# A change to a kernel

A Trainium2 kernel in Tile for eight cores. Each change is traced through the code before it is run; then its result is given, and at the end why.

## The inputs

From the reference program:

~~~python
D_MODEL = 1024
BATCH = 1
SEQ = 1024
DEPTH = 1
HEAD_DIM = 64
N_Q_HEADS = 8
N_KV_HEADS = 2
Q_PER_KV = N_Q_HEADS // N_KV_HEADS
ATTN_WIDTH = N_Q_HEADS * HEAD_DIM
KV_WIDTH = N_KV_HEADS * HEAD_DIM
WINDOW = 128
BLOCK = 128
N_BUCKETS = 32
MAX_DISTANCE = 128
SSM_HEAD_DIM = 64
SSM_HEADS = 8
SSM_GROUPS = 2
HEADS_PER_GROUP = SSM_HEADS // SSM_GROUPS
SSM_WIDTH = SSM_HEADS * SSM_HEAD_DIM
D_STATE = 128
CONV_K = 4
CHUNK = 128
XBC_WIDTH = SSM_WIDTH + 2 * SSM_GROUPS * D_STATE
MIX_WIDTH = ATTN_WIDTH + SSM_WIDTH
IN_WIDTH = ATTN_WIDTH + 2 * KV_WIDTH + SSM_WIDTH + XBC_WIDTH + SSM_HEADS
D_FF = -(-8 * D_MODEL // (3 * 256)) * 256
EPS = 1e-6
kernel_name = "hymba_swa_sink_ssd_adaln_block"
_first_inputs = setup_float32
_narrow_inputs = setup_float32
~~~

The reference program's inputs, by name, type and shape, before any split over the cores:

~~~text
x: bfloat16 [1, 1024, 1024]
c: bfloat16 [1, 1024]
ada_w: bfloat16 [1, 1024, 6144]
ada_b: bfloat16 [1, 6144]
norm1: bfloat16 [1, 1024]
w_in: bfloat16 [1, 1024, 2312]
conv_w: bfloat16 [1, 4, 1024]
conv_b: bfloat16 [1, 1024]
dt_bias: bfloat16 [1, 8]
A_log: bfloat16 [1, 8]
D_skip: bfloat16 [1, 8]
sinks: bfloat16 [1, 8]
attn_out_norm: bfloat16 [1, 512]
ssm_out_norm: bfloat16 [1, 512]
w_o: bfloat16 [1, 1024, 1024]
norm2: bfloat16 [1, 1024]
w_gate_up: bfloat16 [1, 1024, 5632]
w_down: bfloat16 [1, 2816, 1024]
rel_bias: bfloat16 [32, 8]
final_norm: bfloat16 [1024]
~~~

## The kernel

This version passes the check below. Parts that the changes do not touch are left out, as marked.

~~~python
from contextlib import ExitStack
import ml_dtypes
import numpy as np
from concourse import bass, mybir
from concourse.libnrt import (
    TRN2_NUM_CORES_PER_NODE as NODE,
    PhysicalAddress,
    get_dma_mask_from_physical,
    logical_to_physical_core_id,
)
I32 = mybir.dt.int32
BF, F16, F32 = mybir.dt.bfloat16, mybir.dt.float16, mybir.dt.float32
F = mybir.ActivationFunctionType
A = mybir.AluOpType
AX = mybir.AxisListType.X
EPS = 1e-6
NEG = -1.0e30
ALL8 = ("core_a", "core_b", "hbm")
def input_shard_spec():
    return {
        "c": (None, ALL8),
        "ada_w": (None, ALL8, None),
# ... lines 23 to 25 left out
        "sinks": (None, "hbm"),
        "rel_bias": (None, "hbm"),
        "attn_out_norm": (None, "hbm"),
        "ssm_out_norm": (None, "hbm"),
        "w_down": (None, "hbm", None),
    }
def _bucket(dist):
    n = np.maximum(dist, 0)
    large = 16 + (np.log(np.maximum(n, 1) / 16) / np.log(128 / 16) * 16).astype(np.int32)
    return np.where(n < 16, n, np.minimum(large, 31)).astype(np.int32)
def _consts():
    bf = ml_dtypes.bfloat16
    mats = np.zeros((128, 896), np.float32)
    i = np.arange(128)
    mats[:, 0:128] = np.eye(128)
    mats[:, 512:640] = i[:, None] <= i[None, :]
    mats[i, 640 + 127 - i] = 1.0
    mats[:, 768:896] = i[:, None] > i[None, :]
    j = np.arange(384)
    dist = 255 - j
    ok = (dist >= 0) & (dist < 128)
    b = _bucket(dist)
    mats[b[ok], 128 + j[ok]] = 1.0
    mats[32, 128 + j[~ok]] = NEG
    flags = np.zeros((8, 128, 16), np.float32)
    for r in range(8):
        p = r // 2
        row = np.zeros(16, np.float32)
        row[0] = NEG if p == 0 else 0.0
        row[1] = 0.0 if p == 0 else 1.0
        for q in range(3):
            row[2 + q] = 1.0 if q < p else 0.0
            row[5 + q] = 0.0 if q < p else 1.0
        row[8 + 2 * p] = row[9 + 2 * p] = 1.0
        flags[r] = row
    blk = np.zeros((8, 2, 4, 128), np.float32)
    for n in range(8):
        blk[n, n // 4, n % 4] = 1.0
    return mats.astype(bf), flags, blk.reshape(8, 1024).astype(bf)
def _phys(lg, n4):
    return logical_to_physical_core_id(lg, n4, trn_type="TRN2")
def _arms(tc, engines):
    for arm in tc.SwitchCoreId(engines, n=4 * NODE):
        n4 = arm.node_id_4 & 1
        r = arm.logical % 8
        base = arm.logical % NODE - r
        me = arm.pa.phys
        def route(rank, base=base, n4=n4, me=me):
            to = _phys(base + rank, n4)
            pa = PhysicalAddress.from_phys(to)
            return dict(pid=pa.pnc, routing_id=pa.rid, dma_engine_mask=get_dma_mask_from_physical(me, to))
        def incoming(rank, base=base, n4=n4, me=me):
            return bin(get_dma_mask_from_physical(_phys(base + rank, n4), me)).count("1")
        yield r, route, incoming
def kernel(tc, ins, outs):
    nc = tc.nc
    V, S, G, T = nc.vector, nc.scalar, nc.gpsimd, nc.tensor
    mats_np, flags_np, blk_np = _consts()
    mats_d = nc.inline_tensor(mats_np, name="mats_const")
    flags_d = nc.inline_tensor(flags_np, name="flags_const")
    blk_d = nc.inline_tensor(blk_np, name="blk_const")
    out = outs[0]
    ins = {k: v[:] for k, v in ins.items()}
    EXPLN, TANH, SILU = "natural_log_exp_and_others", "exp_and_others", "silu_and_others"
    ET = mybir.EngineType
    es = ExitStack()
    with es:
# ... lines 93 to 95 left out
        dp = es.enter_context(tc.tile_pool(name="dp", bufs=1, space=bass.MemoryType.DRAM))
        def ps(shape, dt=F32, name="ps"):
            return pp.tile(shape, dt, name=name, tag="b")
        def ct(shape, dt, name, tag=None):
            return cp.tile(shape, dt, name=name, tag=tag or name)
        def after(a, *bs):
            for b in bs:
                tc.add_manual_dep(
                    a.ins,
                    b.ins.name,
                    mybir.DependencyInfo(mybir.DependencyClass.Sync, mybir.DependencyReason.DATA),
                    reason="order",
                )
# ... lines 109 to 122 left out
        )
        es.enter_context(tc.manual_schedule(engines={ET.PE, ET.Activation, ET.DVE, ET.Pool}))
        sems = list(cc.sems)
        sem = sems.pop
        ada = ct([128, 6144], BF, "ada")
        c_in = ct([128, 1], BF, "c_in")
        mats = ct([128, 896], BF, "mats")
        row = lambda ap, n: ap.rearrange("o (r f) -> (o r) f", r=n)
        nc.scalar.dma_start(out=c_in[:], in_=ins["c"].rearrange("o (p f) -> p (o f)", f=1))
        G.dma_start(out=ada[:, 1024:2048], in_=ins["ada_w"][0, :, 1024:2048])
        queue = [nc.sync.dma_start(out=ada[:, 0:1024], in_=ins["ada_w"][0, :, 0:1024])]
        def ld(dst, src, depth=2, gate=None):
            d = nc.sync.dma_start(out=dst, in_=src)
            if len(queue) >= depth:
                after(d, queue[-depth])
            if gate is not None:
                after(d, gate)
            queue.append(d)
        pid = nc.sync.partition_id()
        par = pid % 2
        p0 = pid // 2
        gpar = nc.gpsimd.partition_id() % 2
        vpar = nc.vector.partition_id() % 2
        relb = ct([33, 4], BF, "relb")
        V.memset(relb[:], 1.0)
        S.preload_act_table_set(EXPLN)
        xt = ct([128, 3, 1024], BF, "xt")
        ld(xt[:, 1, :], ins["x"][0, bass.ds(p0 * 256, 128), :], 8)
        ld(xt[:, 2, :], ins["x"][0, bass.ds(p0 * 256 + 128, 128), :], 8)
        ld(xt[:, 0, :], ins["x"][0, bass.ds((p0 * 256 + 896) % 1024, 128), :], 8)
        nc.scalar.dma_start(out=relb[0:32, :], in_=ins["rel_bias"])
        ld(mats[:, 0:512], mats_d[:, 0:512], 8)
        prA = ct([64, 128], BF, "prA")
        nc.scalar.dma_start(out=prA[0:48, :], in_=row(ins["ada_b"], 48))
        nc.scalar.dma_start(out=prA[48:56, :], in_=row(ins["norm1"], 8))
        nc.scalar.dma_start(out=prA[56:64, :], in_=row(ins["norm2"], 8))
        prB = ct([20, 128], BF, "prB")
        cwx = ins["conv_w"][0, :, bass.ds(gpar * 256, 256)].rearrange("k (u f) -> k u f", u=2)
        G.dma_start(out=prB[0:8, :], in_=cwx)
        cwb = ins["conv_w"][0].rearrange("k (s f) -> k s f", f=256)[:, 2:4, bass.ds(gpar * 128, 128)]
        G.dma_start(out=prB[8:16, :], in_=cwb)
        G.dma_start(out=prB[16:18, :], in_=row(ins["attn_out_norm"], 2))
        G.dma_start(out=prB[18:20, :], in_=row(ins["ssm_out_norm"], 2))
        ident = mats[:, 0:128]
        onehot = mats[0:33, 128:512]
        triu = mats[:, 512:640]
        anti = mats[:, 640:768]
        slow = mats[:, 768:896]
        kz = ct([128, 2, 384], F16, "kz")
        V.memset(kz[:], 0.0)
        eps = ct([128, 1], F32, "eps")
        V.memset(eps[:], EPS)
        ones1 = ct([1, 128], BF, "ones1")
        V.memset(ones1[:], 1.0)
        ones16 = ct([1, 256], F16, "ones16")
        V.memset(ones16[:], 1.0)
        onesf = ct([128, 128], F32, "onesf")
        V.memset(onesf[:], 1.0)
        def rstd(dst, ms):
            n = ms.shape[-1]
            l = wk.tile([128, 4], F32, name="lnr")
            S.activation(l[:, 0:n], ms, F.Ln, bias=eps[:])
            S.activation(dst, l[:, 0:n], F.Exp, scale=-0.5)
        def rstd_v(dst, ms):
            n = ms.shape[-1]
            m = wk.tile([128, 6], F32, name="nrm")
            w, y, t = m[:, 0:n], m[:, 2 : 2 + n], m[:, 4 : 4 + n]
            V.tensor_scalar(w, ms, EPS, None, A.add)
            V.tensor_scalar(t.bitcast(I32), w.bitcast(I32), 1, None, A.arith_shift_right)
            V.tensor_scalar(y.bitcast(I32), t.bitcast(I32), -1, 0x5F3759DF, A.mult, A.add)
            for o in (y, dst):
                V.tensor_tensor(t, y, y, A.mult)
                V.tensor_tensor(t, t, w, A.mult)
                V.tensor_scalar(t, t, -0.5, 1.5, A.mult, A.add)
                V.tensor_tensor(o, y, t, A.mult)
        ce = ct([128, 1], F32, "ce")
        cond = ct([128, 1], F16, "cond")
        S.activation(ce[:], c_in[:], F.Exp, scale=-1.0)
        V.tensor_scalar(ce[:], ce[:], 1.0, None, A.add)
        V.reciprocal(ce[:], ce[:])
        V.tensor_tensor(cond[:], ce[:], c_in[:], A.mult)
        kzf = kz[:].rearrange("p e f -> p (e f)")
        def warm(n):
            p_ = ps([128, 512], name="warm")
            for _ in range(n):
                T.matmul(p_[:], kzf[:, 0:128], kzf[:, 0:512], start=True, stop=True)
        warm(3)
        pm = ps([128, 16], name="pm")
        for j in range(16):
            T.matmul(pm[:, j : j + 1], ada[:, j * 128 : j * 128 + 128], cond[:], start=True, stop=True)
        warm(5)
        m1 = ct([128, 16], F32, "m1")
        m1_ready = V.tensor_copy(m1[:], pm[:])
        s_ = sem()
        n1 = cc.remote_dma_broadcast_einops(ag1[:], m1[:], remote_sem=s_, repeat="R p f -> S p R f")
        cc.wait_inc(s_, n1, acquire=[ag1[:]])
        win = ins["w_in"][0].rearrange("(k p) c -> p k c", p=128)
        wx = ct([128, 8, 512], BF, "wx")
        wq = ct([128, 8, 384], BF, "wq")
        wv = ct([128, 8, 64], BF, "wv")
        wz = ct([128, 8, 260], BF, "wz")
        ld(wq[:, :, 256:320], win[:, :, bass.ds(par * 64 + 512, 64)], 8, gate=m1_ready)
        ld(wq[:, :, 320:384], win[:, :, bass.ds(par * 64 + 512, 64)], 4)
        ld(wq[:, :, 0:256], win[:, :, bass.ds(par * 256, 256)], 4)
        ld(mats[:, 512:896], mats_d[:, 512:896], 4)
        flags = ct([128, 16], F32, "flags")
        ld(flags[:], flags_d[bass.ds(pid, 1), :, :].rearrange("o p f -> (o p) f"), 5)
        ld(wz[:, :, 256:260], win[:, :, bass.ds(par * 4 + 2304, 4)], 5)
        ld(wx[:, :, 0:256], win[:, :, bass.ds(par * 256 + 1280, 256)], 4)
        ld(wx[:, :, 256:384], win[:, :, bass.ds(par * 128 + 1792, 128)], 3)
        ld(wx[:, :, 384:512], win[:, :, bass.ds(par * 128 + 2048, 128)], 3)
        ld(ada[:, 2048:4096], ins["ada_w"][0, :, 2048:4096], 3)
        ld(wv[:], win[:, :, bass.ds(par * 64 + 640, 64)], 3)
        ld(ada[:, 4096:6144], ins["ada_w"][0, :, 4096:6144], 3)
        ld(wz[:, :, 0:256], win[:, :, bass.ds(par * 256 + 768, 256)], 3)
        blk = ct([8, 2, 512], BF, "blk")
        ld(blk[:].rearrange("p h f -> p (h f)"), blk_d[:, :], 3)
        wo = ct([128, 4, 1024], BF, "wo")
        wov = ins["w_o"][0]
        ld(wo[:, 2:4, :], wov[bass.ds(par * 256 + 512, 256), :].rearrange("(t p) d -> p t d", p=128))
        ld(wo[:, 0:2, :], wov[bass.ds(par * 256, 256), :].rearrange("(t p) d -> p t d", p=128))
        wgu_in = ins["w_gate_up"][0].rearrange("(k p) c -> p k c", p=128)
        wg = ct([128, 8, 1408], BF, "wg")
        wu = ct([128, 8, 1408], BF, "wu")
        chunks = [(o, 256) for o in range(0, 1280, 256)] + [(1280, 128)]
        for o, n in chunks:
            ld(wg[:, :, o : o + n], wgu_in[:, :, bass.ds(par * 1408 + o, n)])
            ld(wu[:, :, o : o + n], wgu_in[:, :, bass.ds(par * 1408 + 2816 + o, n)])
        wd = ct([128, 11, 1024], BF, "wd")
        wdv = ins["w_down"][0].rearrange("(t p) d -> p t d", p=128)
        for o, n in ((0, 2), (2, 2), (4, 2), (6, 2), (8, 2), (10, 1)):
            ld(wd[:, o : o + n, :], wdv[:, o : o + n, :])
        fnb = ct([128, 1024], BF, "fnb")
        fn_ap = ins["final_norm"]
        ld(fnb[:], bass.AP(tensor=fn_ap.tensor, offset=fn_ap.offset, ap=[[0, 128], [1, 1024]]))
        hrow = ct([1, 16], BF, "hrow")
        for n, nm in enumerate(("dt_bias", "A_log", "D_skip", "sinks")):
            G.dma_start(out=hrow[:, 4 * n : 4 * n + 4], in_=ins[nm])
        pf = ps([4, 384], name="pf")
        T.matmul(pf[:], relb[:], onehot, start=True, stop=True)
        ptp = ps([128, 64], BF, "ptp")
        T.transpose(ptp[:], prA[:], mats[0:64, 0:64])
        ptb = ps([128, 20], BF, "ptb")
        T.transpose(ptb[:], prB[:], mats[0:20, 0:20])
        warm(3)
        sq = ct([128, 1024], BF, "sq")
        sqv = ct([128, 1024], BF, "sqv", "diag")
        ss = ct([128, 4], F32, "ss")
        rs = ct([128, 3], F32, "rs")
        def square_v(dst, src, acc):
            V.tensor_tensor_reduce(dst, src, src, 1.0 / 1024, 0.0, A.mult, A.add, acc)
        S.activation(sq[:], xt[:, 1, :], F.Square, scale=1.0 / 32, accum_out=ss[:, 1:2])
        square_v(sqv[:], xt[:, 2, :], ss[:, 2:3])
        S.activation(sq[:, 0:512], xt[:, 0, 0:512], F.Square, scale=1.0 / 32, accum_out=ss[:, 0:1])
        square_v(sqv[:, 0:512], xt[:, 0, 512:1024], ss[:, 3:4])
        V.tensor_tensor(ss[:, 0:1], ss[:, 0:1], ss[:, 3:4], A.add)
        fb = ct([4, 384], BF, "fb")
        V.tensor_copy(fb[:], pf[:])
        fdr = dp.tile([4, 384], BF, name="fdr")
        G.dma_start(out=fdr[:], in_=fb[:])
        rstd(rs[:], ss[:, 0:3])
        dgx = ct([128, 3, 128], F16, "dgx")
        for t in (1, 2, 0):
            V.tensor_scalar(dgx[:, t, :], ident, rs[:, t : t + 1], None, A.mult)
        pc = ct([128, 64], F32, "pc")
        V.tensor_copy(pc[:], ptp[:])
        bias = ct([128, 4, 256], BF, "bias")
        fd = fdr[:]
        win_ap = bass.AP(tensor=fd.tensor, offset=fd.offset, ap=[[1, 128], [384, 4], [1, 256]])
        G.dma_start(out=bias[:], in_=win_ap)
        cbr = ct([1, 512], BF, "cbr")
        G.dma_start(out=cbr[:, 0:256], in_=ins["conv_b"][:, bass.ds(gpar * 256, 256)])
        cbv = ins["conv_b"].rearrange("o (s f) -> o s f", f=256)
        G.dma_start(
            out=cbr[:, 256:512].rearrange("o (s f) -> o s f", s=2), in_=cbv[:, 2:4, bass.ds(gpar * 128, 128)]
        )
        id16 = ct([128, 128], F16, "id16")
        triuf = ct([128, 128], F32, "triuf")
        G.tensor_copy(id16[:], ident)
        G.tensor_copy(triuf[:], triu)
        mod = ct([128, 48], F32, "mod")
        a1 = ct([128, 8], F32, "a1")
        hT = ct([128, 8, 384], F16, "hT")
        pxt = []
        for k in range(8):
            p_ = ps([128, 384], name="pxt")
            for t in (1, 2, 0):
                o = t * 128
                T.matmul(p_[:, o : o + 128], xt[:, t, k * 128 : k * 128 + 128], dgx[:, t, :], start=True, stop=True)
            pxt.append(p_)
        V.tensor_reduce(mod[:, 0:16], ag1[:].rearrange("p r j -> p j r"), AX, A.add)
        V.tensor_tensor(mod[:, 0:16], mod[:, 0:16], pc[:, 0:16], A.add)
        V.scalar_tensor_tensor(a1[:], mod[:, 8:16], 1.0, pc[:, 48:56], A.add, A.mult)
        for k in range(8):
            if k % 2 == 0:
                V.tensor_scalar(hT[:, k, :], pxt[k][:], a1[:, k : k + 1], mod[:, k : k + 1], A.mult, A.add)
            else:
                S.activation(hT[:, k, :], pxt[k][:], F.Identity, bias=mod[:, k : k + 1], scale=a1[:, k : k + 1])
        pcb = ct([128, 20], F32, "pcb")
        V.tensor_copy(pcb[:], ptb[:])
        V.tensor_scalar(pcb[:, 18:20], pcb[:, 18:20], 0.5, None, A.mult)
        diag = ct([128, 16, 128], BF, "diag")
        def taps(u, e=V):
            for k in range(4):
                c_ = 2 * k + u if u < 2 else 6 + 2 * k + u
                e.tensor_scalar(diag[:, 4 * k + u, :], ident, pcb[:, c_ : c_ + 1], 0.5, A.mult, A.mult)
        def b2(ap):
            return ap.unsqueeze(1).to_broadcast([128, 2, 4])
        def jr(ap):
            return ap.rearrange("p (j r) -> p j r", r=4)
        def b64(ap, n=4):
            return ap.unsqueeze(2).to_broadcast([128, n, 64])
        def hv(ap):
            return ap.rearrange("p (r d) -> p r d", d=64)
        qT = ct([128, 2, 256], F16, "qT")
        pk = ps([128, 384], name="pk")
        for k in range(8):
            T.matmul(pk[:], wq[:, k, 256:384], hT[:, k, :], start=k == 0, stop=k == 7)
        def qproj(j):
            pq = [ps([128, 128], name="pq") for _ in range(2)]
            for u in range(2):
                for k in range(8):
                    T.matmul(
                        pq[u][:],
                        wq[:, k, u * 128 : u * 128 + 128],
                        hT[:, k, 128 + j * 128 : 256 + j * 128],
                        start=k == 0,
                        stop=k == 7,
                    )
                S.activation(qT[:, u, j * 128 : j * 128 + 128], pq[u][:], F.Copy, scale=0.125)
        taps(0)
        V.tensor_copy(kz[0:64, 0, :], pk[0:64, :])
        V.tensor_copy(kz[64:128, 1, :], pk[64:128, :])
        qproj(0)
        bias0 = ct([128, 4, 128], BF, "bias0")
        V.tensor_scalar(bias0[:], bias[:, :, 0:128], flags[:, 0:1], None, A.add)
        phb = ps([128, 16], name="phb")
        T.matmul(phb[:], ones1[:], hrow[:], start=True, stop=True)
        hb = ct([128, 16], F32, "hb")
        V.tensor_copy(hb[:], phb[:])
        dtb, alg, dsk, snk = (hb[:, 4 * n : 4 * n + 4] for n in range(4))
        pdt = ps([128, 8], name="pdt")
        for j in range(2):
            for k in range(8):
                T.matmul(
                    pdt[:, 4 * j : 4 * j + 4],
                    hT[:, k, 128 + j * 128 : 256 + j * 128],
                    wz[:, k, 256:260],
                    start=k == 0,
# ... lines 372 to 379 left out
        S.activation(ax[:], ax[:], F.Exp, scale=-1.0)
        S.activation(ax[:], ax[:], F.Ln, bias=1.0)
        S.preload_act_table_set(TANH)
        cb16 = ct([1, 512], F16, "cb16")
        V.tensor_scalar(cb16[:], cbr[:], 0.5, None, A.mult)
        dt_ = ct([128, 8], F32, "dt_")
        V.scalar_tensor_tensor(dt_[:], dtr[:], 0.0, ax[:], A.max, A.add)
        dtA = ct([128, 8], F32, "dtA")
        V.scalar_tensor_tensor(jr(dtA[:]), jr(dt_[:]), -1.0, b2(ea[:]), A.mult, A.mult)
        lts_t = ct([128, 2, 4, 128], F32, "lts")
        def decay_ops(j):
            for r in range(4):
                G.tensor_scalar(lts_t[:, j, r, :], slow, dtA[:, 4 * j + r : 4 * j + r + 1], None, A.mult)
        xbT = ct([128, 4, 264], F16, "xbT")
        def xproj(u, e):
            px = ps([128, 259], name="px")
            for k in range(8):
                T.matmul(px[:], wx[:, k, u * 128 : u * 128 + 128], hT[:, k, 125:384], start=k == 0, stop=k == 7)
            if e is S:
                S.activation(xbT[:, u, 0:259], px[:], F.Copy)
            else:
                V.tensor_copy(xbT[:, u, 0:259], px[:])
            G.tensor_scalar(xbT[:, u, 0:3], xbT[:, u, 0:3], flags[:, 1:2], None, A.mult)
        xcT = ct([128, 4, 256], BF, "xcT")
        def conv(u):
            pcv = ps([128, 256], name="pcv")
            T.matmul(pcv[:], cb16[:, u * 128 : u * 128 + 128], ones16[:], start=True, stop=False)
            for k in (3, 2, 1, 0):
                T.matmul(pcv[:], diag[:, 4 * k + u, :], xbT[:, u, k : k + 256], start=False, stop=k == 0)
            th = wk.tile([128, 256], F32, name="th", tag="c")
            S.activation(th[:], pcv[:], F.Tanh)
            V.scalar_tensor_tensor(xcT[:, u, :], th[:], 1.0, pcv[:], A.add, A.mult)
        ya = ct([128, 2, 256], F16, "ya")
        ssA = ct([128, 2], F32, "ssA")
        at = [{}, {}]
        def scores(j):
            a = at[j]
            a["mx"] = wk.tile([128, 4], F32, name="mx")
            a["esk"] = wk.tile([128, 4], F32, name="esk")
            a["rsum"] = wk.tile([128, 4], F32, name="rsum")
            a["s"] = []
            for u in range(2):
                p_ = ps([128, 2, 256], name="pscore")
                a["s"].append(p_)
                for e in range(2):
                    h = 2 * u + e
                    T.matmul(
                        p_[:, e, :],
                        qT[:, u, j * 128 : j * 128 + 128],
                        kz[:, e, j * 128 : j * 128 + 256],
                        start=True,
                        stop=False,
                    )
                    if j == 0:
                        T.matmul(p_[:, e, 0:128], anti, bias0[:, h, :], start=False, stop=False)
                        T.matmul(p_[:, e, 128:256], anti, bias[:, h, 128:256], start=False, stop=True)
                    else:
                        T.matmul(p_[:, e, :], anti, bias[:, h, :], start=False, stop=True)
        def rowmax(j):
            a = at[j]
            for u in range(2):
                V.tensor_reduce(a["mx"][:, 2 * u : 2 * u + 2], a["s"][u][:], AX, A.max)
            V.tensor_tensor(a["mx"][:], a["mx"][:], snk, A.max)
            V.tensor_tensor(a["esk"][:], snk, a["mx"][:], A.subtract)
            V.tensor_scalar(a["mx"][:], a["mx"][:], -1.0, None, A.mult)
        def probs(j, h0=0, h1=4):
            a = at[j]
            if h0 == 0:
                a["P"] = wk.tile([128, 4, 256], F16, name="Pm", tag="a")
            for h in range(h0, h1):
                S.activation(
                    a["P"][:, h, :],
                    a["s"][h // 2][:, h % 2, :],
                    F.Exp,
                    bias=a["mx"][:, h : h + 1],
                    accum_out=a["rsum"][:, h : h + 1],
                )
            if h1 == 4:
                S.activation(a["esk"][:], a["esk"][:], F.Exp)
        def ptrans(j):
            a = at[j]
            ppt = ps([128, 4, 128], F16, "ppt")
            ppt2 = ps([128, 4, 128], F16, "ppt")
            for h in range(4):
                for s_ in range(2):
# ... lines 465 to 467 left out
            a["PT"] = wk.tile([128, 8, 128], F16, name="PT", tag="b")
# ... lines 469 to 472 left out
        def pvalue(j):
            a = at[j]
            po = ps([128, 4, 64], name="po")
            for h in range(4):
                for s_ in range(2):
                    T.matmul(po[:, h, :], a["PT"][:, 2 * h + s_, :], vt[:, j + s_, :], start=s_ == 0, stop=s_ == 1)
            V.tensor_tensor(hv(ya[:, j, :]), po[:], b64(a["rsum"][:]), A.mult)
            sj = wk.tile([128, 256], BF, name="sj")
            S.activation(sj[:], ya[:, j, :], F.Square, scale=512 ** -0.5, accum_out=ssA[:, j : j + 1])
            s_ = sem()
            n_ = cc.remote_dma_broadcast_einops(agA[:, j, :], ssA[:, j : j + 1], remote_sem=s_, repeat="R p f -> S p (R f)")
            cc.wait_inc(s_, n_, acquire=[agA[:, j, :]])
        def mod2_send():
            pm2 = ps([128, 32], name="pm2")
            for j in range(32):
                T.matmul(pm2[:, j : j + 1], ada[:, 2048 + j * 128 : 2176 + j * 128], cond[:], start=True, stop=True)
            m2 = ct([128, 32], F32, "m2")
            V.tensor_copy(m2[:], pm2[:])
            s_ = sem()
            n2 = cc.remote_dma_broadcast_einops(ag2[:], m2[:], remote_sem=s_, repeat="R p f -> S p R f")
            cc.wait_inc(s_, n2, acquire=[ag2[:]])
        g16 = ct([128, 32], F16, "g16")
        def mod2_recv():
            red = ct([128, 4, 32], F32, "red")
            G.tensor_tensor(red[:], ag2[:, 0:4, :], ag2[:, 4:8, :], A.add)
            G.tensor_tensor(red[:, 0:2, :], red[:, 0:2, :], red[:, 2:4, :], A.add)
            G.tensor_tensor(red[:, 0, :], red[:, 0, :], red[:, 1, :], A.add)
            G.tensor_tensor(mod[:, 16:48], red[:, 0, :], pc[:, 16:48], A.add)
            G.tensor_copy(g16[:, 0:8], mod[:, 16:24])
            G.tensor_scalar(red[:, 1, 0:8], mod[:, 32:40], 1.0, None, A.add)
            G.tensor_tensor(g16[:, 16:24], red[:, 1, 0:8], pc[:, 56:64], A.mult)
            G.tensor_copy(g16[:, 24:32], mod[:, 24:32])
            G.tensor_copy(g16[:, 8:16], mod[:, 40:48])
        sh8 = ct([8, 128], F16, "sh8")
        def shift_rows():
            pg = ps([8, 128], F16, name="psh")
            T.transpose(pg[:], g16[:, 24:32], id16[:])
            V.tensor_copy(sh8[:], pg[:])
        def spread(n, dst):
            for hf in range(2):
                pg = ps([128, 512], name="pg")
                for j in range(4):
                    c_ = n * 8 + hf * 4 + j
                    T.matmul(
                        pg[:, j * 128 : j * 128 + 128],
                        g16[:, c_ : c_ + 1].to_broadcast([128, 128]),
                        id16[:],
                        start=True,
                        stop=True,
                    )
                S.activation(dst[:, hf * 512 : hf * 512 + 512], pg[:], F.Copy)
# ... lines 524 to 529 left out
        def zproj(j):
            pz = ps([128, 256], name="pz")
            for k in range(8):
                T.matmul(pz[:], hT[:, k, 128 + j * 128 : 256 + j * 128], wz[:, k, 0:256], start=k == 0, stop=k == 7)
            th = wk.tile([128, 256], F32, name="th", tag="c")
            S.activation(th[:], pz[:], F.Tanh, scale=0.5)
            V.scalar_tensor_tensor(zs[:, j, :], th[:], 1.0, pz[:], A.add, A.mult)
        def gate_decay(j):
            G.tensor_tensor(hv(Ez[:, j, :]), hv(zs[:, j, :]), b64(ecd[:, 4 * j : 4 * j + 4]), A.mult)
        yd = ct([128, 2, 256], F32, "yd")
        def ssd_mats(j):
            cs = slice(j * 128, j * 128 + 128)
            pb = ps([128, 4, 128], name="pb")
            for r in range(4):
                T.matmul(pb[:, r, :], lts_t[:, j, r, :], triuf[:], start=True, stop=True)
            L = wk.tile([128, 4, 128], BF, name="L", tag="b")
            S.activation(L[:], pb[:], F.Exp)
            pcb_ = ps([128, 128], name="pcb")
            T.matmul(pcb_[:], xcT[:, 2, cs], xcT[:, 3, cs], start=True, stop=True)
            at[j]["L"], at[j]["cb"] = L, pcb_
        def ssd_w(j):
            cbm = wk.tile([128, 128], BF, name="cbm")
            V.tensor_tensor(cbm[:], at[j]["cb"][:], triu, A.mult)
            V.tensor_tensor(W[:, j], at[j]["L"][:], cbm[:].unsqueeze(1).to_broadcast([128, 4, 128]), A.mult)
        def ssd_y(j):
            py = ps([128, 256], name="py")
            for r in range(4):
                o = slice(r * 64, r * 64 + 64)
                T.matmul(py[:, o], W[:, j, r, :], xdt[:, j, o], start=True, stop=False)
                T.matmul(py[:, o], dI[:, r, :], xr[:, j, o], start=False, stop=True)
            V.tensor_tensor(yd[:, j, :], py[:], zs[:, j, :], A.mult)
# ... lines 561 to 564 left out
        def carry_weights():
            G.tensor_tensor(De[:], agDq[:, 0:3, bass.ds(gpar, 1), :].rearrange("p q g f -> p q (g f)"), fl4(2), A.mult)
            G.tensor_tensor(De[:], De[:], fl4(5), A.add)
            G.tensor_copy(wts[:, 0], fl4(2))
            G.tensor_tensor(wts[:, 0, 1, :], wts[:, 0, 1, :], De[:, 2, :], A.mult)
            G.tensor_tensor(De[:, 1, :], De[:, 1, :], De[:, 2, :], A.mult)
            G.tensor_tensor(wts[:, 0, 0, :], wts[:, 0, 0, :], De[:, 1, :], A.mult)
            G.tensor_tensor(wts[:, 1], wts[:, 0], cd[:, 0, :].unsqueeze(1).to_broadcast([128, 3, 4]), A.mult)
        yT = ct([128, 2, 4, 128], BF, "yT")
        agTq = agT[:].rearrange("p (q g) f -> p q g f", g=2)
        def carry(j):
            m_ = mst[:, j].rearrange("p q (r d) -> p q r d", d=64)
            src = agTq[:, 0:3, bass.ds(vpar, 1), :].rearrange("p q g (r d) -> p q (g r) d", d=64)
            V.tensor_tensor(m_, src, wts[:, j].unsqueeze(3).to_broadcast([128, 3, 4, 64]), A.mult)
        def state_out(j):
            cs = slice(j * 128, j * 128 + 128)
            pyo = ps([128, 256], name="pyo")
            at[j]["pyo"] = pyo
            if j:
                T.matmul(pyo[:], xcT[:, 3, cs], S0[:], start=True, stop=False)
            for q in range(3):
                T.matmul(pyo[:], xcT[:, 3, cs], mst[:, j, q, :], start=(q == 0 and j == 0), stop=q == 2)
        def mixer_out(j):
            pyo = at[j]["pyo"]
            yg = wk.tile([128, 256], F32, name="yg", tag="c")
            V.tensor_tensor(yg[:], pyo[:], Ez[:, j, :], A.mult)
            V.tensor_tensor(yg[:], yg[:], yd[:, j, :], A.add)
            sj = wk.tile([128, 256], BF, name="sj")
            rr = wk.tile([128, 2], F32, name="rr")
            S.activation(sj[:], yg[:], F.Square, scale=1.0 / 32, accum_out=rr[:, 0:1])
            r8 = wk.tile([128, 8], F32, name="r8")
# ... lines 596 to 598 left out
            yn = wk.tile([128, 256], F16, name="yns")
            V.tensor_scalar(yn[:], yg[:], rr[:, 0:1], None, A.mult)
            dg = wk.tile([128, 128], F16, name="dg")
# ... lines 602 to 612 left out
        def w_out(j):
            for hf in range(2):
                o = slice(hf * 512, hf * 512 + 512)
                p_ = ps([128, 512], name="pw")
                for f in (2, 3, 0, 1):
                    T.matmul(p_[:], yT[:, j, f, :], wo[:, f, o], start=f == 2, stop=f == 1)
                V.tensor_tensor(tx[:, j, o], p_[:], gb[:, 0, o], A.mult)
        def swap(dst, src, cuts):
            ss_ = [sem() for _ in cuts]
            for r, route, incoming in _arms(tc, [ET.Pool]):
                to = route(r ^ 1)
                for s_, (a, b) in zip(ss_, cuts):
                    cc.remote_dma(dst[:, a:b], src[:, a:b], remote_sem=s_, **to)
            for s_, (a, b) in zip(ss_, cuts):
                cc.wait_inc(s_, 16, acquire=[dst[:, a:b]], expected_ns=2000)
# ... lines 628 to 630 left out
        HALVES = [(0, 512), (512, 1024)]
        CUTS = [(0, 512), (512, 768), (768, 1024)]
        def resid(j, d, a, b, cuts=HALVES):
            for n, (lo, hi) in enumerate(cuts):
                p_ = ps([128, 512], name="pw")
                d[j, n] = p_[:, 0 : hi - lo]
                T.matmul(d[j, n], ident, a[:, lo:hi], start=True, stop=False)
                T.matmul(d[j, n], ident, b[:, lo:hi], start=False, stop=False)
        def shift_start(j):
            fin[j]["pt"] = []
            for hf in range(2):
                pt = ps([128, 4, 128], name="pth")
                T.matmul(pt[:].rearrange("p k f -> p (k f)"), sh8[:], blk[:, hf, :], start=True, stop=False)
                fin[j]["pt"].append(pt)
        def ffn_in(j):
            s2 = wk.tile([128, 2], F32, name="s2")
            x1a = wk.tile([128, 1024], BF, name="x1a", tag="a")
            fin[j]["x1a"] = x1a
            hs = [slice(0, 512), slice(512, 1024)]
            for hf in range(2):
                T.matmul(pw[j, hf], ident, rx[:, j, hs[hf]], start=False, stop=True)
            for hf in range(2):
                S.activation(sq[:, hs[hf]], pw[j, hf], F.Square, scale=1.0 / 32, accum_out=s2[:, hf : hf + 1])
            for hf in (1, 0):
                V.tensor_tensor(x1a[:, hs[hf]], pw[j, hf], a2b[:, hs[hf]], A.mult)
            r1 = wk.tile([128, 1], F32, name="r1f")
            V.tensor_tensor(r1[:], s2[:, 0:1], s2[:, 1:2], A.add)
            (rstd_v if j else rstd)(r1[:], r1[:])
            dg = wk.tile([128, 128], F16, name="dg")
            V.tensor_scalar(dg[:], id16[:], r1[:], None, A.mult)
            fin[j]["dg"] = dg
        def ffn_in2(j):
            dg, x1a = fin[j]["dg"], fin[j]["x1a"]
            rows = slice(j * 128, j * 128 + 128)
            for hf in range(2):
                pt = fin[j]["pt"][hf]
                for k_ in range(4):
                    c_ = slice((hf * 4 + k_) * 128, (hf * 4 + k_) * 128 + 128)
                    T.matmul(pt[:, k_, :], x1a[:, c_], dg[:], start=False, stop=k_ == 3)
                if hf:
                    V.tensor_copy(h2T[:, 4:8, rows], pt[:])
                else:
                    S.activation(h2T[:, 0:4, rows], pt[:], F.Copy)
        def x1_copy(j):
            for hf in range(2):
                o = slice(hf * 512, hf * 512 + 512)
                S.activation(x1[:, j, o], pw[j, hf], F.Copy)
        def ffn_up(j, i0):
            rows = slice(j * 128, j * 128 + 128)
# ... lines 680 to 691 left out
            sg = wk.tile([128, 2, 128], F32, name="sg", tag="c")
# ... lines 693 to 695 left out
        def ffn_down(j, a, b):
            p_ = ps([128, 512], name="pd")
            for f in range(11):
                T.matmul(p_[:, 0 : b - a], actT[:, f, j * 128 : j * 128 + 128], wd[:, f, a:b], start=f == 0, stop=f == 10)
            V.tensor_tensor(td[:, j, a:b], p_[:, 0 : b - a], gb[:, 1, a:b], A.mult)
        def ffn_down0():
            p_ = [ps([128, 512], name="pd") for _ in range(2)]
            for f in range(11):
                for hf in range(2):
                    o = slice(hf * 512, hf * 512 + 512)
                    T.matmul(p_[hf][:], actT[:, f, 0:128], wd[:, f, o], start=f == 0, stop=f == 10)
            for hf in range(2):
                o = slice(hf * 512, hf * 512 + 512)
                V.tensor_tensor(td[:, 0, o], p_[hf][:], gb[:, 1, o], A.mult)
        def final_sum(j, cuts):
            s2 = wk.tile([128, 4], F32, name="s2")
            V.memset(s2[:], 0.0)
            fin[j]["s2"] = s2
            for n, (a, b) in enumerate(cuts):
                dst = pd[j, n]
                T.matmul(dst, ident, rx2[:, j, a:b], start=False, stop=True)
                S.activation(sq[:, a:b], dst, F.Square, scale=1.0 / 32, accum_out=s2[:, n : n + 1])
        def final(j, cuts):
            s2 = fin[j]["s2"]
            r1 = wk.tile([128, 1], F32, name="r1f")
            V.tensor_reduce(r1[:], s2[:], AX, A.add)
            (rstd if j else rstd_v)(r1[:], r1[:])
            yb = wk.tile([128, 512], BF, name="yb", tag="b")
            for n, (a, b) in enumerate(cuts[1:]):
                S.activation(yb[:, a - 512 : b - 512], pd[j, n + 1], F.Copy, scale=r1[:])
            V.scalar_tensor_tensor(yo[:, j, 0, :], pd[j, 0], r1[:], fnb[:, 0:512], A.mult, A.mult)
            V.tensor_tensor(yo[:, j, 1, :], yb[:], fnb[:, 512:1024], A.mult)
        ov = out[0].rearrange("(p t q) d -> t q p d", p=4, t=2, q=128)
        def gather(j):
            ss_ = [sem() for _ in range(3)]
            for r, route, incoming in _arms(tc, [ET.Pool, ET.SP]):
# ... lines 732 to 735 left out
                if r == 0:
                    nc.sync.dma_start(out=ov[j, :, 0], in_=yo[:, j].rearrange("p h f -> p (h f)"))
                    for q, s_ in enumerate(ss_):
                        n_ = incoming(2 * q + 2) + incoming(2 * q + 3)
                        cc.wait_inc(s_, n_, acquire=[gath[:, j, q]])
                        nc.sync.dma_start(out=ov[j, :, q + 1], in_=gath[:, j, q])
        xproj(0, S)
        scores(0)
        rowmax(0)
        taps(1)
        pa = ps([128, 16], name="pa")
        T.matmul(pa[:, 0:8], triuf[:], dtA[:], start=True, stop=True)
        T.matmul(pa[:, 8:16], onesf[:], dtA[:], start=True, stop=True)
        xproj(1, S)
        probs(0, 0, 2)
        decay_ops(0)
# ... lines 752 to 755 left out
        V.tensor_tensor(dec[:, 0:4], dec[:, 4:8], acs[:, 12:16], A.add)
        taps(2)
        xproj(2, V)
        S.activation(dec[:], dec[:], F.Exp)
        ecd = ct([128, 16], F32, "ecd")
# ... lines 761 to 770 left out
        V.tensor_tensor(dtd[:, 8:12], dec[:, 4:8], dt_[:, 0:4], A.mult)
        conv(0)
        probs(0, 2, 3)
        conv(1)
        probs(0, 3, 4)
        conv(2)
        carry_weights()
        ptx = ps([128, 2, 256], BF, "ptx")
# ... lines 779 to 784 left out
        for j in range(2):
            T.transpose(ptB[:, j, :], xcT[:, 2, j * 128 : j * 128 + 128], ident)
        S.activation(Br, ptB[:], F.Copy)
        pT = ps([128, 256], name="pT")
        for j in range(2):
# ... lines 790 to 794 left out
        cc.wait_inc(s_, nT, acquire=[agT[:]])
        S.activation(xr[:], ptx[:], F.Copy)
        vt = ct([128, 3, 64], F16, "vt")
        pv = ps([128, 3, 64], name="pv")
        for t in range(3):
            for k in range(8):
                T.matmul(pv[:, t, :], hT[:, k, t * 128 : t * 128 + 128], wv[:, k, :], start=k == 0, stop=k == 7)
        S.activation(vt[:], pv[:], F.Copy)
        pvalue(0)
        taps(3)
        xproj(3, S)
        mod2_send()
        conv(3)
        late = ct([128, 6, 1024], BF, "late", "ada")
        td, yo = late[:, 0:2], late[:, 2:4].rearrange("p j (h f) -> p j h f", h=2)
        gb = ct([128, 2, 1024], F16, "gb", "diag")
        a2b = late[:, 4].bitcast(F16)
        decay_ops(1)
        dI = ct([128, 4, 128], BF, "dI")
        for r in range(4):
            V.tensor_scalar(dI[:, r, :], ident, dsk[:, r : r + 1], None, A.mult)
        V.tensor_tensor(hv(flat2(xdt)), hv(flat2(xr[:])), b64(dt_[:], 8), A.mult)
        mid = ct([128, 3, 1024], BF, "mid", "wx")
        W = mid[:, 0].rearrange("p (j r f) -> p j r f", j=2, r=4)
        mst = mid[:, 1:3].rearrange("p j f -> p (j f)")[:, 0:1536].rearrange("p (j q f) -> p j q f", j=2, q=3)
        zproj(0)
        qproj(1)
        ssd_mats(0)
        zproj(1)
        tx = ct([128, 2, 1024], BF, "tx", "wz")
        h2T = ct([128, 8, 256], F16, "h2T", "wq")
        actT = ct([128, 11, 256], BF, "actT", "hT")
        S.preload_act_table_set(EXPLN)
        gate_decay(0)
        ssd_w(0)
        carry(0)
        ssd_y(0)
        state_out(0)
        mod2_recv()
        scores(1)
        spread(0, gb[:, 0])
        mixer_out(0)
        w_out(0)
        swap(rx[:, 0], tx[:, 0], HALVES)
        rowmax(1)
        gate_decay(1)
        probs(1)
        spread(2, a2b)
        shift_rows()
        ssd_mats(1)
        ssd_w(1)
        resid(0, pw, xt[:, 1, :], tx[:, 0])
        shift_start(0)
        V.tensor_tensor(hv(xdec[:, 2, :]), hv(xr[:, 0, :]), b64(dtd[:, 8:12]), A.mult)
        pS = ps([128, 256], name="pS")
        T.matmul(pS[:], Br[:, 0, :], xdec[:, 2, :], start=True, stop=True)
        ffn_in(0)
        ffn_in2(0)
        S.preload_act_table_set(SILU)
        S0 = ct([128, 256], BF, "S0")
        V.tensor_copy(S0[:], pS[:])
        carry(1)
        ffn_up(0, 0)
        x1_copy(0)
        ptrans(1)
        ffn_up(0, 2)
        pvalue(1)
        ssd_y(1)
        state_out(1)
        ffn_up(0, 4)
        mixer_out(1)
# ... lines 866 to 884 left out
        for i0 in (4, 6, 8, 10):
            ffn_up(1, i0)
        S.preload_act_table_set(EXPLN)
        for a, b in CUTS:
            ffn_down(1, a, b)
# ... lines 890 to 895 left out
~~~

## The check

Each version is built for the chip and then run in the instruction-level simulator with its race detector on. The run must end, and the outputs must be finite and agree with the reference within bounds. A version can fail by a data race, a semaphore race, a deadlock, NaN or inf, wrong values, a read of memory that it has not written, or a refusal by the build. The simulator fills memory that was never written with NaN and refuses most reads of bytes that still belong to an earlier tile. Tile gives a tile its slot at its first write; tiles of one tag take their slots in the order in which the code first writes them, while other ready work may be reordered; a deadlock over slots is found when the kernel is built. The race detector takes semaphore waits and drains, with what follows from them, as order. Queue order serves between TensorE's matmuls and transposes, except in the row-tile case below; on another engine it does not order a compute instruction's write after an earlier compute instruction's read, whatever the distance. It also counts as data races, when nothing orders them, two engines on one PSUM bank and 32-partition quadrant, reads included; two matmuls from different row tiles of one tiling mode into one bank and quadrant; and two Pool instructions in which different Q7 cores both read or both write the same 16 partitions, the cores being counted from each operand's start partition. A wait on an engine's compute instruction covers its earlier compute instructions. Most reads of SBUF or PSUM bytes last written under another tensor's name are refused, padding included.

## Change 1, to the kernel above

~~~diff
--- before.py
+++ after.py
@@ -35,18 +35,19 @@
     return np.where(n < 16, n, np.minimum(large, 31)).astype(np.int32)
 def _consts():
     bf = ml_dtypes.bfloat16
-    mats = np.zeros((128, 896), np.float32)
+    mats = np.zeros((128, 512), np.float32)
     i = np.arange(128)
     mats[:, 0:128] = np.eye(128)
-    mats[:, 512:640] = i[:, None] <= i[None, :]
-    mats[i, 640 + 127 - i] = 1.0
-    mats[:, 768:896] = i[:, None] > i[None, :]
+    mats[:, 128:256] = i[:, None] <= i[None, :]
+    mats[i, 256 + 127 - i] = 1.0
+    mats[:, 384:512] = i[:, None] > i[None, :]
+    onehot = np.zeros((33, 384), np.float32)
     j = np.arange(384)
     dist = 255 - j
     ok = (dist >= 0) & (dist < 128)
     b = _bucket(dist)
-    mats[b[ok], 128 + j[ok]] = 1.0
-    mats[32, 128 + j[~ok]] = NEG
+    onehot[b[ok], j[ok]] = 1.0
+    onehot[32, j[~ok]] = NEG
     flags = np.zeros((8, 128, 16), np.float32)
     for r in range(8):
         p = r // 2
@@ -61,7 +62,7 @@
     blk = np.zeros((8, 2, 4, 128), np.float32)
     for n in range(8):
         blk[n, n // 4, n % 4] = 1.0
-    return mats.astype(bf), flags, blk.reshape(8, 1024).astype(bf)
+    return mats.astype(bf), onehot.astype(bf), flags, blk.reshape(8, 1024).astype(bf)
 def _phys(lg, n4):
     return logical_to_physical_core_id(lg, n4, trn_type="TRN2")
 def _arms(tc, engines):
@@ -80,8 +81,9 @@
 def kernel(tc, ins, outs):
     nc = tc.nc
     V, S, G, T = nc.vector, nc.scalar, nc.gpsimd, nc.tensor
-    mats_np, flags_np, blk_np = _consts()
+    mats_np, oh_np, flags_np, blk_np = _consts()
     mats_d = nc.inline_tensor(mats_np, name="mats_const")
+    oh_d = nc.inline_tensor(oh_np, name="onehot_const")
     flags_d = nc.inline_tensor(flags_np, name="flags_const")
     blk_d = nc.inline_tensor(blk_np, name="blk_const")
     out = outs[0]
@@ -126,10 +128,12 @@
         sem = sems.pop
         ada = ct([128, 6144], BF, "ada")
         c_in = ct([128, 1], BF, "c_in")
-        mats = ct([128, 896], BF, "mats")
+        mats = ct([128, 512], BF, "mats")
         row = lambda ap, n: ap.rearrange("o (r f) -> (o r) f", r=n)
         nc.scalar.dma_start(out=c_in[:], in_=ins["c"].rearrange("o (p f) -> p (o f)", f=1))
-        G.dma_start(out=ada[:, 1024:2048], in_=ins["ada_w"][0, :, 1024:2048])
+        nc.scalar.dma_start(out=ada[:, 1024:2048], in_=ins["ada_w"][0, :, 1024:2048])
+        oh = ct([33, 384], BF, "oh")
+        nc.scalar.dma_start(out=oh[:], in_=oh_d[:, :])
         queue = [nc.sync.dma_start(out=ada[:, 0:1024], in_=ins["ada_w"][0, :, 0:1024])]
         def ld(dst, src, depth=2, gate=None):
             d = nc.sync.dma_start(out=dst, in_=src)
@@ -145,29 +149,26 @@
         vpar = nc.vector.partition_id() % 2
         relb = ct([33, 4], BF, "relb")
         V.memset(relb[:], 1.0)
+        nc.scalar.dma_start(out=relb[0:32, :], in_=ins["rel_bias"])
         S.preload_act_table_set(EXPLN)
         xt = ct([128, 3, 1024], BF, "xt")
         ld(xt[:, 1, :], ins["x"][0, bass.ds(p0 * 256, 128), :], 8)
         ld(xt[:, 2, :], ins["x"][0, bass.ds(p0 * 256 + 128, 128), :], 8)
         ld(xt[:, 0, :], ins["x"][0, bass.ds((p0 * 256 + 896) % 1024, 128), :], 8)
-        nc.scalar.dma_start(out=relb[0:32, :], in_=ins["rel_bias"])
-        ld(mats[:, 0:512], mats_d[:, 0:512], 8)
+        ld(mats[:, 0:128], mats_d[:, 0:128], 8)
         prA = ct([64, 128], BF, "prA")
-        nc.scalar.dma_start(out=prA[0:48, :], in_=row(ins["ada_b"], 48))
-        nc.scalar.dma_start(out=prA[48:56, :], in_=row(ins["norm1"], 8))
-        nc.scalar.dma_start(out=prA[56:64, :], in_=row(ins["norm2"], 8))
+        nc.sync.dma_start(out=prA[0:48, :], in_=row(ins["ada_b"], 48))
+        nc.sync.dma_start(out=prA[48:56, :], in_=row(ins["norm1"], 8))
+        nc.sync.dma_start(out=prA[56:64, :], in_=row(ins["norm2"], 8))
         prB = ct([20, 128], BF, "prB")
         cwx = ins["conv_w"][0, :, bass.ds(gpar * 256, 256)].rearrange("k (u f) -> k u f", u=2)
         G.dma_start(out=prB[0:8, :], in_=cwx)
         cwb = ins["conv_w"][0].rearrange("k (s f) -> k s f", f=256)[:, 2:4, bass.ds(gpar * 128, 128)]
         G.dma_start(out=prB[8:16, :], in_=cwb)
-        G.dma_start(out=prB[16:18, :], in_=row(ins["attn_out_norm"], 2))
-        G.dma_start(out=prB[18:20, :], in_=row(ins["ssm_out_norm"], 2))
         ident = mats[:, 0:128]
-        onehot = mats[0:33, 128:512]
-        triu = mats[:, 512:640]
-        anti = mats[:, 640:768]
-        slow = mats[:, 768:896]
+        triu = mats[:, 128:256]
+        anti = mats[:, 256:384]
+        slow = mats[:, 384:512]
         kz = ct([128, 2, 384], F16, "kz")
         V.memset(kz[:], 0.0)
         eps = ct([128, 1], F32, "eps")
@@ -206,7 +207,16 @@
             p_ = ps([128, 512], name="warm")
             for _ in range(n):
                 T.matmul(p_[:], kzf[:, 0:128], kzf[:, 0:512], start=True, stop=True)
-        warm(3)
+        warm(2)
+        pf = ps([4, 384], name="pf")
+        T.matmul(pf[:], relb[:], oh[:], start=True, stop=True)
+        fb = ct([4, 384], BF, "fb")
+        V.tensor_copy(fb[:], pf[:])
+        fdr = dp.tile([4, 384], BF, name="fdr")
+        G.dma_start(out=fdr[:], in_=fb[:])
+        G.dma_start(out=prB[16:18, :], in_=row(ins["attn_out_norm"], 2))
+        G.dma_start(out=prB[18:20, :], in_=row(ins["ssm_out_norm"], 2))
+        warm(2)
         pm = ps([128, 16], name="pm")
         for j in range(16):
             T.matmul(pm[:, j : j + 1], ada[:, j * 128 : j * 128 + 128], cond[:], start=True, stop=True)
@@ -224,7 +234,7 @@
         ld(wq[:, :, 256:320], win[:, :, bass.ds(par * 64 + 512, 64)], 8, gate=m1_ready)
         ld(wq[:, :, 320:384], win[:, :, bass.ds(par * 64 + 512, 64)], 4)
         ld(wq[:, :, 0:256], win[:, :, bass.ds(par * 256, 256)], 4)
-        ld(mats[:, 512:896], mats_d[:, 512:896], 4)
+        ld(mats[:, 128:512], mats_d[:, 128:512], 4)
         flags = ct([128, 16], F32, "flags")
         ld(flags[:], flags_d[bass.ds(pid, 1), :, :].rearrange("o p f -> (o p) f"), 5)
         ld(wz[:, :, 256:260], win[:, :, bass.ds(par * 4 + 2304, 4)], 5)
@@ -258,8 +268,10 @@
         hrow = ct([1, 16], BF, "hrow")
         for n, nm in enumerate(("dt_bias", "A_log", "D_skip", "sinks")):
             G.dma_start(out=hrow[:, 4 * n : 4 * n + 4], in_=ins[nm])
-        pf = ps([4, 384], name="pf")
-        T.matmul(pf[:], relb[:], onehot, start=True, stop=True)
+        bias = ct([128, 4, 256], BF, "bias")
+        fd = fdr[:]
+        win_ap = bass.AP(tensor=fd.tensor, offset=fd.offset, ap=[[1, 128], [384, 4], [1, 256]])
+        G.dma_start(out=bias[:], in_=win_ap)
         ptp = ps([128, 64], BF, "ptp")
         T.transpose(ptp[:], prA[:], mats[0:64, 0:64])
         ptb = ps([128, 20], BF, "ptb")
@@ -274,22 +286,14 @@
         S.activation(sq[:], xt[:, 1, :], F.Square, scale=1.0 / 32, accum_out=ss[:, 1:2])
         square_v(sqv[:], xt[:, 2, :], ss[:, 2:3])
         S.activation(sq[:, 0:512], xt[:, 0, 0:512], F.Square, scale=1.0 / 32, accum_out=ss[:, 0:1])
+        pc = ct([128, 64], F32, "pc")
+        V.tensor_copy(pc[:], ptp[:])
         square_v(sqv[:, 0:512], xt[:, 0, 512:1024], ss[:, 3:4])
         V.tensor_tensor(ss[:, 0:1], ss[:, 0:1], ss[:, 3:4], A.add)
-        fb = ct([4, 384], BF, "fb")
-        V.tensor_copy(fb[:], pf[:])
-        fdr = dp.tile([4, 384], BF, name="fdr")
-        G.dma_start(out=fdr[:], in_=fb[:])
         rstd(rs[:], ss[:, 0:3])
         dgx = ct([128, 3, 128], F16, "dgx")
         for t in (1, 2, 0):
             V.tensor_scalar(dgx[:, t, :], ident, rs[:, t : t + 1], None, A.mult)
-        pc = ct([128, 64], F32, "pc")
-        V.tensor_copy(pc[:], ptp[:])
-        bias = ct([128, 4, 256], BF, "bias")
-        fd = fdr[:]
-        win_ap = bass.AP(tensor=fd.tensor, offset=fd.offset, ap=[[1, 128], [384, 4], [1, 256]])
-        G.dma_start(out=bias[:], in_=win_ap)
         cbr = ct([1, 512], BF, "cbr")
         G.dma_start(out=cbr[:, 0:256], in_=ins["conv_b"][:, bass.ds(gpar * 256, 256)])
         cbv = ins["conv_b"].rearrange("o (s f) -> o s f", f=256)
@@ -300,6 +304,9 @@
         triuf = ct([128, 128], F32, "triuf")
         G.tensor_copy(id16[:], ident)
         G.tensor_copy(triuf[:], triu)
+        pcb = ct([128, 20], F32, "pcb")
+        V.tensor_copy(pcb[:], ptb[:])
+        G.tensor_scalar(pcb[:, 18:20], pcb[:, 18:20], 0.5, None, A.mult)
         mod = ct([128, 48], F32, "mod")
         a1 = ct([128, 8], F32, "a1")
         hT = ct([128, 8, 384], F16, "hT")
@@ -318,9 +325,6 @@
                 V.tensor_scalar(hT[:, k, :], pxt[k][:], a1[:, k : k + 1], mod[:, k : k + 1], A.mult, A.add)
             else:
                 S.activation(hT[:, k, :], pxt[k][:], F.Identity, bias=mod[:, k : k + 1], scale=a1[:, k : k + 1])
-        pcb = ct([128, 20], F32, "pcb")
-        V.tensor_copy(pcb[:], ptb[:])
-        V.tensor_scalar(pcb[:, 18:20], pcb[:, 18:20], 0.5, None, A.mult)
         diag = ct([128, 16, 128], BF, "diag")
         def taps(u, e=V):
             for k in range(4):
@@ -350,12 +354,24 @@
                         stop=k == 7,
                     )
                 S.activation(qT[:, u, j * 128 : j * 128 + 128], pq[u][:], F.Copy, scale=0.125)
-        taps(0)
+        taps(0, G)
+        taps(1, G)
         V.tensor_copy(kz[0:64, 0, :], pk[0:64, :])
         V.tensor_copy(kz[64:128, 1, :], pk[64:128, :])
         qproj(0)
         bias0 = ct([128, 4, 128], BF, "bias0")
         V.tensor_scalar(bias0[:], bias[:, :, 0:128], flags[:, 0:1], None, A.add)
+        xbT = ct([128, 4, 264], F16, "xbT")
+        def xproj(u, e):
+            px = ps([128, 259], name="px")
+            for k in range(8):
+                T.matmul(px[:], wx[:, k, u * 128 : u * 128 + 128], hT[:, k, 125:384], start=k == 0, stop=k == 7)
+            if e is S:
+                S.activation(xbT[:, u, 0:259], px[:], F.Copy)
+            else:
+                V.tensor_copy(xbT[:, u, 0:259], px[:])
+            G.tensor_scalar(xbT[:, u, 0:3], xbT[:, u, 0:3], flags[:, 1:2], None, A.mult)
+        xproj(0, S)
         phb = ps([128, 16], name="phb")
         T.matmul(phb[:], ones1[:], hrow[:], start=True, stop=True)
         hb = ct([128, 16], F32, "hb")
@@ -390,16 +406,6 @@
         def decay_ops(j):
             for r in range(4):
                 G.tensor_scalar(lts_t[:, j, r, :], slow, dtA[:, 4 * j + r : 4 * j + r + 1], None, A.mult)
-        xbT = ct([128, 4, 264], F16, "xbT")
-        def xproj(u, e):
-            px = ps([128, 259], name="px")
-            for k in range(8):
-                T.matmul(px[:], wx[:, k, u * 128 : u * 128 + 128], hT[:, k, 125:384], start=k == 0, stop=k == 7)
-            if e is S:
-                S.activation(xbT[:, u, 0:259], px[:], F.Copy)
-            else:
-                V.tensor_copy(xbT[:, u, 0:259], px[:])
-            G.tensor_scalar(xbT[:, u, 0:3], xbT[:, u, 0:3], flags[:, 1:2], None, A.mult)
         xcT = ct([128, 4, 256], BF, "xcT")
         def conv(u):
             pcv = ps([128, 256], name="pcv")
@@ -739,10 +745,8 @@
                         n_ = incoming(2 * q + 2) + incoming(2 * q + 3)
                         cc.wait_inc(s_, n_, acquire=[gath[:, j, q]])
                         nc.sync.dma_start(out=ov[j, :, q + 1], in_=gath[:, j, q])
-        xproj(0, S)
         scores(0)
         rowmax(0)
-        taps(1)
         pa = ps([128, 16], name="pa")
         T.matmul(pa[:, 0:8], triuf[:], dtA[:], start=True, stop=True)
         T.matmul(pa[:, 8:16], onesf[:], dtA[:], start=True, stop=True)
@@ -801,10 +805,10 @@
                 T.matmul(pv[:, t, :], hT[:, k, t * 128 : t * 128 + 128], wv[:, k, :], start=k == 0, stop=k == 7)
         S.activation(vt[:], pv[:], F.Copy)
         pvalue(0)
+        xproj(3, S)
         taps(3)
-        xproj(3, S)
+        conv(3)
         mod2_send()
-        conv(3)
         late = ct([128, 6, 1024], BF, "late", "ada")
         td, yo = late[:, 0:2], late[:, 2:4].rearrange("p j (h f) -> p j h f", h=2)
         gb = ct([128, 2, 1024], F16, "gb", "diag")
@@ -817,19 +821,19 @@
         mid = ct([128, 3, 1024], BF, "mid", "wx")
         W = mid[:, 0].rearrange("p (j r f) -> p j r f", j=2, r=4)
         mst = mid[:, 1:3].rearrange("p j f -> p (j f)")[:, 0:1536].rearrange("p (j q f) -> p j q f", j=2, q=3)
+        ssd_mats(0)
         zproj(0)
+        ssd_w(0)
+        carry(0)
+        gate_decay(0)
+        state_out(0)
+        ssd_y(0)
+        zproj(1)
+        S.preload_act_table_set(EXPLN)
         qproj(1)
-        ssd_mats(0)
-        zproj(1)
         tx = ct([128, 2, 1024], BF, "tx", "wz")
         h2T = ct([128, 8, 256], F16, "h2T", "wq")
         actT = ct([128, 11, 256], BF, "actT", "hT")
-        S.preload_act_table_set(EXPLN)
-        gate_decay(0)
-        ssd_w(0)
-        carry(0)
-        ssd_y(0)
-        state_out(0)
         mod2_recv()
         scores(1)
         spread(0, gb[:, 0])
~~~

### Trace

**Step 1. Hunks in order.**
- `_consts`: `mats` goes from 896 to 512 columns; a separate `onehot` array of shape (33, 384) is returned.
- `kernel` head: four results are unpacked and `oh_d` is added.
- Loads: `mats` becomes [128, 512]. `ada[:, 1024:2048]` moves from the Pool queue to the Activation queue. `oh` is new, `relb` is loaded earlier, and `prA` moves to SP.
- The views `triu`, `anti`, `slow` are re-based, and `onehot` is removed.
- The chain `pf`, `fb`, `fdr` moves before `pm`, with `warm(2)` on each side. The last two `prB` loads follow it.
- The second `mats` load covers 128:512.
- The `bias` load moves before `ptp`, and the `pc` copy moves between the squares.
- `pcb` moves before `pxt`; its 0.5 scaling goes to Pool.
- `taps(0)` and `taps(1)` go to Pool (tag "diag"). `xproj(0, S)` moves before `phb`.
- `xproj(3)`, `taps(3)`, `conv(3)`, `mod2_send` are reordered.
- `ssd_mats(0)` to `zproj(1)`, `qproj(1)` and the table preload are reordered (tags "wx", "wz", "wq", "hT").

**Step 2. Do the constant columns agree?** Old: identity 0, one-hot 128..511, triu 512, anti 640, slow 768. New: identity 0, triu 128, anti 256 (`mats[i, 256 + 127 - i]` runs from column 383 for i=0 to 256 for i=127), slow 384..511. The views are `mats[:, 128:256]`, `256:384`, `384:512`. They match. One-hot columns now start at 0: `onehot[b[ok], j[ok]]`, and row 32 carries NEG. `oh[:]` is [33, 384], `relb[:]` is [33, 4], so `pf` is [4, 384], 1536 bytes, one bank. Bytes per partition: 1792 before, 1024 + 768 = 1792 after. No growth.

**Step 3. Are the bytes written before the first read?** `ld(mats[:, 0:128], ...)` covers `ident`, `mats[0:64, 0:64]` and `mats[0:20, 0:20]`. `ld(mats[:, 128:512], ...)` precedes, in code, the first reader `G.tensor_copy(triuf[:], triu)`. `oh` is fully loaded, 33 rows by 384. `relb` gets `V.memset` on 33 rows, then rows 0:32 by DMA, with row 32 left at 1.0. That write after write crosses engines, and Tile derives the wait. The `prB` rows 0:8, 8:16, 16:18, 18:20 are all written before `T.transpose(ptb[:], prB[:], ...)`. `prA` rows 0:48, 48:56, 56:64 are also complete.

**Step 4. Can the moved bias chain race in DRAM?** `G.dma_start(out=fdr[:], in_=fb[:])` and later `G.dma_start(out=bias[:], in_=win_ap)` share the Pool queue. The Trainium skill says queue order does not order two DMAs; only the completion semaphore does. `win_ap` names `fd.tensor`, the tile's own tensor, so the read is an access to `fdr` in Tile's history and gets its wait. The largest offset is 127 + 3·384 + 255 = 1534, under 1536. Closed.

**Step 5. Can the new early waits form a cycle?** PE: `warm(2)` needs `kz` from V; `pf` needs `relb` and `oh`; then `warm(2)` and `pm`. V: memsets, the `ce` chain, the `fb` copy, the `m1` copy. Activation issues c_in, ada, oh and relb, the last waiting only for V's first memset. Pool issues `fdr` after `fb`, before the broadcast of `m1`. SP: the gate `m1_ready` holds the first `wq` load. `prA` is needed by `ptp`, which stands after `pm` on PE and whose reader on V comes after `m1`, so even `prA` issued behind the gated load ends. Nothing before `m1` reads something gated on `m1`.

**Step 6. Does `pcb` on two engines stay ordered?** V writes all 20 columns from `ptb`; `G.tensor_scalar(pcb[:, 18:20], ...)` rewrites two in SBUF in place, all operands from partition 0. Pool touches no PSUM: `ptb` is read by V. The write after V's write, and V's later `taps(2)` reads, are tracked accesses to one tile. Each Q7 core sees only its own 16 partitions. Moving the copy releases the `ptb` bank before `pxt` is consumed, which shortens its life.

**Step 7. Taps on Pool.** For u=0, k=0..3: c_ = 0, 2, 4, 6; for u=1: 1, 3, 5, 7. Outputs are `diag` rows 4k+u: 0, 4, 8, 12, then 1, 5, 9, 13. All operands are SBUF, the pointer scalar is fp32 [128, 1], and the second scalar is immediate. `decay_ops` is the same instruction with one operation. Tag "diag": first writes in order are `sqv`, `diag`, `gb`. `diag` now waits across engines for V's `square_v`, which precedes on V and needs nothing from Pool's taps. `gb` is first written in `spread(0)`, after `conv(3)` on PE.

**Step 8. `xproj(0, S)` early.** `xbT` and `xproj` are defined just before it; `wx`, `hT` and `flags` are already written in code order. PE: 8 matmuls into `px`, 259 fp32 columns, one bank; Activation copies, which frees it; Pool scales columns 0:3. Pool's earlier taps need `pcb` and `ident` only. `conv(0)` reads up to column 258 of `xbT`, which was written.

**Step 9. `conv(3)` before `mod2_send`.** Does a cross-core wait loop arise? `mod2_send` sends `m2` before its wait. `conv(3)` needs Pool's edge scaling in `xproj(3)`, which follows the `agA` wait of `pvalue(0)` in code, as before. Every core's `agA` send precedes that. The `sem()` calls keep their order: `pvalue`, then `mod2_send`. `late` on "ada" is first written after the last `ada` read.

**Step 10. The SSD reorder.** PE: `ssd_mats(0)`, `zproj(0)`, `state_out(0)`, `ssd_y(0)`, `zproj(1)`, `qproj(1)`. V: `zs` 0, `cbm`, `W`, `carry(0)`, `yd`, `zs` 1. `state_out(0)` waits for V's `carry(0)`, which needs `wts` and `agT`, both produced earlier. `ssd_y(0)` needs `W`, `xdt`, `dI`, `zs` 0. No PE item waits on a V item standing behind something later on PE. `pyo` holds one bank until `mixer_out(0)`, as `state_out(0)` still precedes `scores(1)`. Closures: `W` and `mst` are assigned before the calls, and `tx` is used only in `w_out`.

**Step 11. Slot tags.** "wx": `mid` is first written by `ssd_w(0)`, after `xproj(3)`. "wz": `tx` is written in `w_out(0)`, after `zproj(1)`. "wq" and "hT": last read `qproj(1)`, first rewritten in `ffn_in2` and `ffn_up`. The work tag "c" order is conv 3, zproj 0, zproj 1, yg, unchanged; "b" keeps `PT`, `L`.

**Step 12. Tables.** `exp_and_others` has Exp and Tanh, so `L` and both `th` run before `preload_act_table_set(EXPLN)`, which stands after `zproj(1)`; `qproj(1)` uses Copy, a filler in every set per the Trainium skill.

**Step 13. Forecast.** No fault was met. The left-out parts of `mixer_out` and `ptrans` are not judged. The riskiest new access is Pool writing `diag` over `sqv`'s slot with `pcb` shared by V and Pool; `diag = ct([128, 16, 128], BF, "diag")`, a tracked tile whose slot comes after V's last `square_v`, closes it. The version is expected to pass.

Verdict before the run: it passes the check (chance of passing: 86 in 100).

### Result

The version passed the check.

## Why change 1 passed

A near version was refused by the build:

~~~text
ValueError: I-292 (InstTensorCopy): ins[0], tensor 'ptb_260', is in PSUM, which the Pool engine (nc.gpsimd) cannot read or write, and the compiler refuses it. Issue this instruction on nc.vector or nc.scalar, or give it a tensor in SBUF
~~~

From that version to this one:

~~~diff
--- before.py
+++ after.py
@@ -306,5 +306,5 @@
         G.tensor_copy(triuf[:], triu)
         pcb = ct([128, 20], F32, "pcb")
-        G.tensor_copy(pcb[:], ptb[:])
+        V.tensor_copy(pcb[:], ptb[:])
         G.tensor_scalar(pcb[:, 18:20], pcb[:, 18:20], 0.5, None, A.mult)
         mod = ct([128, 48], F32, "mod")
~~~

The change gives Pool new work, and the likeliest break is work whose input lies in PSUM. `ptb` is a `ps(...)` tile written by `T.transpose(ptb[:], prB[:], ...)`. This version evacuates it with `V.tensor_copy(pcb[:], ptb[:])`. Only then does `G.tensor_scalar(pcb[:, 18:20], ...)` run, with SBUF on both sides.

The near version differs in that one line, `G.tensor_copy(pcb[:], ptb[:])`. The build refused it, naming `ins[0]`, tensor `ptb_260`, in PSUM, which Pool cannot read or write. The message states the rule, and the Trainium skill's PSUM page agrees.

The other new Pool work also stays in SBUF: `taps(0, G)` and `taps(1, G)` read `ident` and `pcb` and write `diag`. V's copy before Pool's scaling is a tracked dependency on one tile. The moved `fdr` write and `bias` read are ordered as accesses to one tile; the last element read is 127 + 1152 + 255 = 1534 of 1536.

The trace in hindsight. The forecast was right. Step 6 decided it: "Pool touches no PSUM: `ptb` is read by V" is exactly the line the near version breaks. Step 13 names Pool's write of `diag`, with `pcb` shared by V and Pool, as the riskiest access instead; the refusal puts the sharper edge at the read of `ptb` that fills `pcb`. Step 10 is too narrow in saying that `tx` is used only in `w_out`: `swap(rx[:, 0], tx[:, 0], HALVES)` and `resid(0, pw, xt[:, 1, :], tx[:, 0])` read it too, both after `w_out(0)`, so its conclusion stands. Step 9 need not weigh the `agA` wait against Pool's scaling: by default `cc.wait_inc` executes nothing and holds no engine, and this core's later accesses to the acquired part of `agA` wait for the count. The numbers recount: 1792 bytes of constants either way, 1534 below 1536, tap columns 0, 2, 4, 6 and 1, 3, 5, 7, and convolution column 258 all hold. The pass settles the doubts about slot order at the build, and those about early waits for the simulator only; the chip is not run. `mixer_out` and `ptrans` were named as unjudged; the definitions of `xdt` and `zs`, on which step 10 relies, are in left-out lines, and step 10 does not mention the moved `gate_decay(0)`, which reads `zs` on Pool after `zproj(0)` has written it.

To carry over. When elementwise work moves to Pool, check where each operand lives: the copy out of a PSUM tile must stay on VectorE or ScalarE, and only the steps on the SBUF copy may move.
